# A change to a kernel

A Trainium2 kernel in Tile. Each change is traced through the code before it is run; then its result is given, and at the end why.

## The inputs

From the reference program:

~~~python
D_MODEL = 1024
BATCH = 1
SEQ = 512
DEPTH = 1
HEAD_DIM = 64
A_HEADS = 6
A_BRANCHES = ((128, 1), (512, 4), (2048, 16))
B_HEADS = 4
B_KEY_DIM = 32
B_VAL_DIM = 64
B_GATE_RANK = 16
B_GATE_TAU = 16.0
B_CHUNK = 16
C_HEADS = 6
C_BLOCK = 256
C_TOPK = 3
C_QCHUNK = 16
REL_BUCKETS = 32
REL_MAX_DIST = 2048
D_FF = 4 * D_MODEL
EPS = 1e-6
NEG_INF = -1e30
A_WIDTH = A_HEADS * HEAD_DIM
B_QK = B_HEADS * B_KEY_DIM
B_WIDTH = B_HEADS * B_VAL_DIM
C_WIDTH = C_HEADS * HEAD_DIM
MIX_WIDTH = A_WIDTH + B_WIDTH + C_WIDTH
IN_SIZES = (A_WIDTH, A_WIDTH, A_WIDTH, B_QK, B_QK, B_WIDTH, B_WIDTH, B_GATE_RANK, C_WIDTH, C_WIDTH, C_WIDTH)
IN_WIDTH = sum(IN_SIZES)
kernel_name = "hybrid_dilated_gla_moba_block"
_drawn_inputs = setup_inputs
def setup_inputs(seed: int = 0) -> dict:
    key = jax.random.key(seed)
    ks = jax.random.split(key, 14)
    f32 = jnp.float32
    nrm = lambda k, shape, s: (jax.random.normal(k, shape, f32) * s)
    return {
        "x": nrm(ks[0], (BATCH, SEQ, D_MODEL), 1.0),
        "norm1_w": 1.0 + nrm(ks[1], (DEPTH, D_MODEL), 0.02),
        "w_in": nrm(ks[2], (DEPTH, D_MODEL, IN_WIDTH), D_MODEL ** -0.5),
        "gla_w_a2": nrm(ks[3], (DEPTH, B_GATE_RANK, B_QK), B_GATE_RANK ** -0.5),
        "gla_b_a": nrm(ks[4], (DEPTH, B_QK), 0.1),
        "gla_norm_w": 1.0 + nrm(ks[5], (DEPTH, B_WIDTH), 0.02),
        "w_out": nrm(ks[6], (DEPTH, MIX_WIDTH, D_MODEL), MIX_WIDTH ** -0.5),
        "norm2_w": 1.0 + nrm(ks[7], (DEPTH, D_MODEL), 0.02),
        "w_ff1": nrm(ks[8], (DEPTH, D_MODEL, D_FF), D_MODEL ** -0.5),
        "w_ff2": nrm(ks[9], (DEPTH, D_FF, D_MODEL), D_FF ** -0.5),
        "rel_bias": nrm(ks[10], (REL_BUCKETS, A_HEADS + C_HEADS), 0.2),
        "final_norm_w": 1.0 + nrm(ks[11], (D_MODEL,), 0.02),
    }
def setup_inputs(seed=0):
    import zlib
    import numpy as np
    out = dict(_drawn_inputs(seed))
    spreads = {}
    factors = {'norm1_w': 3.58,
     'gla_b_a': 4.015,
     'gla_norm_w': 8.0,
     'norm2_w': 10.307,
     'final_norm_w': 8.026,
     'rel_bias': 3.944}
    for name, (base, spread) in spreads.items():
        noise = np.random.default_rng([zlib.crc32(name.encode()), seed]).standard_normal(out[name].shape)
        drawn = base * np.exp(spread * noise) if base else spread * noise
        out[name] = __import__('jax').numpy.asarray(drawn.astype(out[name].dtype))
    for name, factor in factors.items():
        out[name] = (out[name] * factor).astype(out[name].dtype)
    return out
~~~

## The kernel

This version passes the check below. Parts that the changes do not touch are left out, as marked.

~~~python
import math
from contextlib import ExitStack
import numpy as np
import concourse.bass as bass
import concourse.tile as tile
from concourse import mybir
from concourse._compat import with_exitstack
F32 = mybir.dt.float32
F32R = mybir.dt.float32r
I32 = mybir.dt.int32
AF = mybir.ActivationFunctionType
OP = mybir.AluOpType
AX = mybir.AxisListType
S = 512
D = 1024
KT = D // 128
NT = S // 128
NB = S // 128
EPS = 1e-6
BIG = 1e30
LEVELS = (64, 32, 16, 8, 4, 2, 1)
KBS = ((2,), (1, 3), (0,))
KO = (0, 1, 3, 4, 2, 5, 6, 7)
TAU = 1.0 / 16.0
LC, LT, LW, LN, WARM = 1.0, 0.5, 1.0, 0.0, 9
BIGS, SLOTS, WPAIRS, SCRATCH = 43, 22, 5, 2048
NC = 5
# ... lines 28 to 38 stand in the diff
    def __init__(self, eng, method, args, kw):
        self.eng, self.method, self.args, self.kw = eng, method, args, kw
        self.out = args[0]
        self.part = 128 if method == "dma_start" else args[0].shape[0]
        outs = [args[0]]
        inner = [a for a in list(args[1:]) + [v for k, v in kw.items() if k != "accum_out"] if isinstance(a, bass.AP)]
        if kw.get("accum_op") is not None:
            inner.append(args[0])
        if kw.get("accum_out") is not None:
            outs.append(kw["accum_out"])
        if method == "tensor_tensor_reduce":
            outs.append(inner.pop())
        self.outs = [part_name(o) for o in outs]
        self.ins = [part_name(a) for a in inner]
        n = 1
        for c in args[0].shape[1:]:
            n *= c
        if eng == "tensor":
            wide, long = inner[-1].dtype == F32, max(n, 250) / 2400
            if method != "matmul":
                self.cost = 0.109
            elif wide and inner[-1].shape[0] == 32:
                self.cost = 0.061
            elif wide:
                self.cost = n / 1200 if args[0].shape[0] == 64 else 0.002 + max(n / 600, 0.21)
            else:
                self.cost = 0.0135 + long
        elif eng == "scalar":
            few = sum(a.shape[-1] == 1 and n > 4 for a in inner) + ("accum_out" in kw)
            self.cost = 0.09 + n / 1200 + 0.093 * few
        elif eng == "vector":
# ... lines 70 to 73 left out
            rate = 2.1 if method == "tensor_tensor_scan" or method == "copy_predicated" and args[0].shape[-1] < 4 else rate
            self.cost = 0.075 + n * rate / 1000 + 0.06 * sum(a.shape[-1] == 1 and n > 4 for a in inner)
        elif eng == "gpsimd":
            self.cost = 0.15 + n * (0.9 if method == "memset" else 2.1) / 1000
        if method == "dma_start":
            self.cost = 0.06 if eng != "gpsimd" else 1.0 if "accum_op" in kw else 0.6
            self.size = 4 * n * args[0].shape[0] * (2 if "accum_op" in kw else 1)
# ... lines 81 to 89 left out
PE, ACT, DVE, POOL, SP = (Engine(n) for n in ("tensor", "scalar", "vector", "gpsimd", "sync"))
class Plan:
    LAT = 0.12
    def __init__(self, nc, resources):
        self.nc = nc
        self.part = dict(scalar=128, vector=128)
        self.clock = dict(tensor=0.0, scalar=0.0, vector=0.0, gpsimd=0.0, sync=0.0, dge=0.0, dma=0.0)
        self.ready = {}
        self.done = {}
        self.free = {k: [0.0] * n for k, n in resources.items()}
        self.streams = []
        self.now = 0.0
    def spawn(self, gen, prio=0):
        self.streams.append(dict(gen=gen, prio=prio, item=None, at=self.now, sent=None, n=len(self.streams)))
    def fire(self, key, t=None):
        self.done[key] = self.now if t is None else t
    def give(self, res):
        self.free[res].append(self.now)
    def start(self, op, at):
        shift = 0.12 * (op.eng in self.part and min(op.part, self.part[op.eng]) < 128)
        return max([self.clock[op.eng] + shift, at] + [self.ready.get(n, 0.0) for n in op.ins])
    def issue(self, op, at):
# ... lines 112 to 116 left out
        if op.method == "dma_start":
            self.clock["dge"] = max(self.clock["dge"], t) + 0.47
            self.clock["dma"] = max(self.clock["dma"], self.clock["dge"] + 0.65) + op.size / 360e3 * (1 + 0.3 * ("turn" in op.outs[0] + op.ins[0]))
            end = self.clock["dma"] + (ZL if op.outs[0][:2] == "zt" else 3.0 if op.outs[0][:2] == "wl" else 0.9 if op.eng != "gpsimd" or "accum_op" in op.kw else PL)
        for n in op.outs:
            self.ready[n] = max(self.ready.get(n, 0.0), end + self.LAT)
        return end
    def best(self, st):
        def end(o):
            return self.start(o, st["at"]) + o.cost + st["item"].late.get(o.eng, 0.0)
        return min(st["item"].ops, key=end) if isinstance(st["item"], Any) else st["item"]
    def run(self):
        while self.streams:
            cand, moved = None, False
            for st in list(self.streams):
                while True:
                    if st["item"] is None:
                        try:
                            moved = True
                            self.now = st["sent"] if st["sent"] is not None else st["at"]
# ... lines 137 to 141 left out
                    if isinstance(it, tuple):
# ... lines 143 to 145 left out
                        elif kind == "wait":
# ... lines 147 to 156 left out
                        continue
# ... lines 158 to 160 left out
                    if cand is None or (t, st["prio"], st["n"]) < cand[:3]:
                        cand = (t, st["prio"], st["n"], st, o)
                    break
            if cand is None:
                if moved:
                    continue
# ... lines 167 to 169 left out
            t, _, _, st, o = cand
# ... lines 171 to 175 left out
def hybrid_block_kernel(ctx: ExitStack, tc: tile.TileContext, x0_d, xT_d, x_d, w0_d, wv_d, wqk_d, w1_d, w2_d,
# ... lines 177 to 184 left out
    BANKS = dict(mm=2, s=2, pt=2, o=1, g=1)
    plan = Plan(nc, dict(BANKS, raw=3, w=WPAIRS, big=BIGS, raw1=9, raw2=8, part=5, lev=4, cnt=1, few=1))
    spawn, fire, give = plan.spawn, plan.fire, plan.give
    late = dict(copy=LC, tt=LT)
    def slot(name, dt=F32, shape=(128, 512)):
        return sp.tile(list(shape), dt, name=name, tag="slot", bufs=SLOTS)
    def big(name, dt=F32, shape=(128, 1024)):
        return wp.tile(list(shape), dt, name=name, tag="big", bufs=BIGS)
    def small(name, shape):
        return sp.tile(list(shape), F32, name=name, tag="small_" + "_".join(map(str, shape)), bufs=16 if shape[1] <= 2 else 8 if shape[1] == 4 else 3)
    def bank(tag, name):
        return ps.tile([128, 512], F32, name=name, tag=tag, bufs=BANKS[tag])
    def f32(ap):
        return ap.bitcast(F32)
    def copy(out, src):
        return Any(ACT.activation(out, src, AF.Copy), DVE.tensor_copy(out, src), late=dict(vector=late["copy"]))
    def tt(out, a, b, op, dve=None):
        return Any(DVE.tensor_tensor(out, a, b, op=op), POOL.tensor_tensor(out, a, b, op=op),
                   late=dict(vector=late["tt"] if dve is None else dve))
# ... lines 204 to 226 left out
    for _ in range(2):
# ... lines 228 to 234 left out
    for _ in range(8):
# ... lines 236 to 240 left out
    def piece(key, src, n=1024):
        pieces.append((key, src, n))
    def fetch():
        for key, src, n in pieces[1:]:
# ... lines 245 to 256 left out
            raw = raws[key] = big("wraw")
            yield SP.dma_start(raw[:, :n], src)
            fire(("raw", key))
    def parts(key, src, n=1024, dram=None):
# ... lines 261 to 263 left out
        hi = big("wh", F32R)
        lo = big("wl", F32R)
# ... lines 266 to 281 left out
        yield POOL.dma_start(lo, dram, accum_op=OP.add)
# ... lines 283 to 287 left out
    def cut():
        for key, src, n in pieces:
            if key[0] in ("x", "x3"):
                continue
            yield ("wait", ("raw", key))
# ... lines 293 to 342 left out
    def sums1(u):
# ... lines 344 to 352 left out
        if u < 2:
            yield ("wait", ("yr", 2, 1) if u == 0 else ("yr", 1, 1))
# ... lines 355 to 364 left out
        yield DVE.tensor_tensor(a21, a11, a21, op=OP.add)
        fire(("B1", u, 4))
        yield DVE.tensor_tensor(a11, s1, a11, op=OP.add)
        fire(("B1", u, 2))
        yield ("wait", ("cut1", u, 3))
        yield DVE.tensor_tensor(a12, a12, a11, op=OP.add)
# ... lines 371 to 375 left out
        for _ in range((0, 0, 1, 1, 1, 1, 1)[n] if u == 0 else (0, 0, 1, 0, 1, 2, 1)[n]):
            give("big")
        for _ in range((0, 0, 1, 1, 1, 1, 1)[n] if u == 0 else (0, 0, 0, 0, 1, 2, 1)[n]):
            give("raw1")
    quads = {}
    def fetch2():
        yield ("wait", ("cut1", 1, 3))
        for c in range(1, NC):
            last = c == NC - 1
            B[c] = {}
            for ns, q in (((0,), (0, 0)), ((4, 2) if last else (4, 2, 6), (1, 1)), ((1,), (1, 0)), ((6,), (1, 1)), ((3,), (0, 1)), ((5,), (1, 1))):
                if ns == (6,) and not last:
                    continue
                ts = []
# ... lines 390 to 402 left out
    def sums2(c, ns):
        def added(ts, q):
            for ip in range(2):
                yield POOL.dma_start(ts[ip], w2_d[c, q[0], q[1], ip], accum_op=OP.add)
        ts = B[c][ns[0]]
# ... lines 408 to 446 left out
        for ip in range(2):
# ... lines 448 to 451 left out
        for ip in range(2):
# ... lines 453 to 458 left out
        for ip in range(2):
# ... lines 460 to 463 left out
        for ip in range(2):
# ... lines 465 to 468 left out
    B = {}
# ... lines 470 to 497 left out
    def scaled_x(k):
        if k == 0:
# ... lines 500 to 505 left out
            yield ("wait", ("wh", ("0", 0)))
# ... lines 507 to 516 left out
        yield ACT.activation(xh[k], xT[k], AF.Copy, scale=nw[:, 0, k:k + 1])
# ... lines 518 to 525 left out
        yield DVE.tensor_tensor(ssx, ssx, sq, op=OP.add)
        fire(("ssx", k))
    def newton(y, m, t):
        yield DVE.tensor_tensor(t, y, y, op=OP.mult)
        yield DVE.scalar_tensor_tensor(t, t, -0.5, m, op0=OP.mult, op1=OP.mult)
        yield DVE.scalar_tensor_tensor(y, t, 1.5, y, op0=OP.add, op1=OP.mult)
    def rsqrt(y, m, t):
        yield ACT.activation(y, m, AF.Ln)
        yield ACT.activation(y, y, AF.Exp, scale=-0.5)
# ... lines 535 to 545 left out
        yield POOL.dma_start(gw, bass.AP(tensor=gw_d.tensor, offset=gw_d.offset, ap=[[0, 128], [1, 256]]))
# ... lines 547 to 568 left out
        yield DVE.tensor_tensor(dl, diag, f32(dh), op=OP.subtract)
# ... lines 570 to 573 left out
        yield [PE.matmul(rps, ones, d, start=(d is dh), stop=(d is dl)) for d in (dh, dl)]
# ... lines 575 to 605 left out
    hs = [{} for _ in range(NC)]
    def halves(c, f):
        j, ip, i = f // 4, f // 2 % 2, f % 2
        if (j, ip) not in hs[c]:
# ... lines 610 to 614 left out
    def mix_out(k, src, res, p=None):
# ... lines 616 to 633 left out
    def first():
        for k in range(KT):
            yield ("wait", ("xh", k) if k else "xh00")
            yield ("wait", ("wh", ("0", k)))
            wh, wl = loaded.pop(("0", k))
# ... lines 639 to 653 left out
    def gla():
# ... lines 655 to 672 left out
        yield PE.matmul(zps, wa2, alT, start=True, stop=True)
        ab = slot("ab")
        la = slot("la")
        yield ACT.activation(ab, zps, AF.Abs, bias=bav)
        yield DVE.tensor_scalar(la, zps, bav, 0.0, op0=OP.add, op1=OP.min)
# ... lines 678 to 680 left out
        yield DVE.tensor_tensor(kB, acc_k, R, op=OP.mult)
# ... lines 682 to 685 left out
        yield ACT.activation(ab, ab, AF.Exp, scale=-1.0)
        yield ACT.activation(ab, ab, AF.Ln, bias=1.0)
        yield DVE.tensor_tensor(la, la, ab, op=OP.subtract)
        b = slot("b")
        yield DVE.tensor_tensor_scan(b, smask, la, 0.0, op0=OP.mult, op1=OP.add)
        fire("b")
        attn = []
        for _ in range(2):
# ... lines 694 to 701 left out
        for l0 in range(0, len(LEVELS), 2):
# ... lines 703 to 718 left out
            if len(pair) == 1:
# ... lines 720 to 726 left out
                ops += [PE.matmul(up, kend[:, n * 128:(n + 1) * 128], vB[n // 2][:, n % 2, :], start=(n % 2 == 0), stop=True,
                                  skip_group_check=True) for n, up in enumerate(ups)]
# ... lines 729 to 770 left out
        for _ in range(3):
# ... lines 772 to 816 left out
        yield ACT.activation(ek, ek, AF.Exp, scale=TAU)
        yield DVE.tensor_tensor(ek, kB, ek, op=OP.mult)
# ... lines 819 to 821 left out
        yield ACT.activation(eq, b, AF.Exp, scale=TAU)
        yield DVE.tensor_tensor(eq, qB, eq, op=OP.mult)
        qk = slot("qk")
        yield DVE.tensor_tensor(qk, qB, kB, op=OP.mult)
# ... lines 826 to 840 left out
    def attention(e):
# ... lines 842 to 846 left out
        for p in range(6):
# ... lines 848 to 884 left out
            for kbs in KBS:
# ... lines 886 to 888 left out
                pt = bank("pt", "ptp")
# ... lines 890 to 899 left out
    def values():
        for ps_ in ((0, 1), (2, 3), (4, 5)):
# ... lines 902 to 914 left out
            for p, po in zip(ps_, pos):
# ... lines 916 to 923 left out
                for kbs in () if p in XP else KBS:
                    th = [st.pop(("th", p, e, kbs))[0] for e in range(2)]
                    n = 0
                    for kb in kbs:
                        w_ = slice(n, n + 512 - 128 * kb)
                        n = w_.stop
                        for e in range(2):
# ... lines 931 to 933 left out
                            ops.append(PE.matmul(po[rows, 128 * kb:], v, th[e][:, w_], start=(kb == 2), stop=(kb == 0),
                                                 skip_group_check=True))
# ... lines 936 to 945 left out
        yield ACT.activation(P, P, AF.Exp, bias=mn, scale=-1.0, accum_out=z[:, key[2]:key[2] + 1])
# ... lines 947 to 963 left out
    def moved(p, e, P):
# ... lines 965 to 973 left out
        both = ("turned", p) in plan.done
# ... lines 975 to 1001 left out
    def dense(acc, w, ah, al, first, last, ks=range(8), cols=slice(0, 512), k0=0):
        wh, wl = w
        ks = list(ks)
        for i, k in enumerate(ks):
            w_ = slice((k0 + i) * 128, (k0 + i + 1) * 128)
            yield [PE.matmul(acc, ww[:, w_], xx[:, cols], start=(first and i + j == 0),
                             stop=(last and i == len(ks) - 1 and j == 2))
                   for j, (ww, xx) in enumerate(((wh, ah[k]), (wh, al[k]), (wl, ah[k])))]
    def v_out(g, t, acc):
        n = 512 if g else 256
        v = vS[g, t] = vT[(g, t - t % 2) if g else (0, 0)][:, t % (2 if g else 4)]
        yield ACT.activation(v, acc[:, :n], AF.Copy, scale=rstd[:, t:t + 1])
        fire(("v", g, t))
        if not g:
            sg, rg = (x[:, t % 2] for x in gates[t // 2])
            yield ACT.activation(rg, acc[:, n:], AF.Copy, scale=nrstd[:, t:t + 1])
        give("mm")
# ... lines 1019 to 1021 left out
        yield [DVE.tensor_scalar(sg, rg, 80.0, None, op0=OP.min), DVE.tensor_tensor(rg, rg, gw, op=OP.mult)]
# ... lines 1023 to 1025 left out
    def v_proj(g):
        if not gates:
            gates.extend(tuple(slot(x, shape=(128, 2, 256)) for x in ("sg", "rg")) for _ in range(2))
        hl = []
        for c in range(4):
            yield ("wait", ("w", ("v", g, c)))
            hl.append(loaded.pop(("v", g, c)))
        for t in range(NT):
            yield ("take", "mm")
            acc = bank("mm", "vps")
            ts = slice(t * 128, (t + 1) * 128)
            for k in range(KT):
                wh, wl = hl[k // 2]
                w_ = slice((k % 2) * 512, (k % 2) * 512 + 512)
                yield [PE.matmul(acc, xx[:, ts], ww[:, w_], start=(k + j == 0), stop=(k == 7 and j == 2))
                       for j, (xx, ww) in enumerate(((xh[k], wh), (xl[k], wh), (xh[k], wl)))]
# ... lines 1042 to 1051 left out
            if t % (2 if g else 4) == 0:
                yield ("take", "big")
                vT[g, t] = big("v", shape=(128, 2, 512) if g else (128, 4, 256))
                if t:
                    fire("vT")
            spawn(v_out(g, t, acc), 0.5)
    def q_out(p, acc):
        yield ("wait", "R")
        tq = slot("tq")
        rv = bass.AP(tensor=acc.tensor, offset=acc.offset + 127, ap=[acc.ap[0], [128, NB], [-1, 128]])
        yield DVE.tensor_tensor(tq.rearrange("p (n l) -> p n l", l=128), rv,
                                Rn8.rearrange("p (n l) -> p n l", l=128), op=OP.mult)
        give("mm")
# ... lines 1065 to 1070 left out
        yield DVE.tensor_tensor(q2[0][64:128], tq[0:64], f32(q2[0][0:64]), op=OP.subtract)
        yield DVE.tensor_tensor(q2[1][0:64], tq[64:128], f32(q2[1][64:128]), op=OP.subtract)
        fire(("q", p))
    def k_out(p, acc):
        tk = slot("tk")
        yield DVE.tensor_tensor(tk, acc, R, op=OP.mult)
        give("mm")
# ... lines 1078 to 1087 left out
        yield DVE.tensor_tensor(kl[0][0:64], tk[0:64], f32(k2[0][0:64]), op=OP.subtract)
        yield DVE.tensor_tensor(kl[1][64:128], tk[64:128], f32(k2[1][64:128]), op=OP.subtract)
# ... lines 1090 to 1092 left out
    klz = [big("klz", F32R, (128, 2, 512)) for _ in range(3)]
    klz = [[k[:, e] for e in range(2)] for k in klz]
    for _ in range(3):
        plan.free["big"].pop()
    def qk_proj(p):
        for i, out in enumerate((q_out, k_out)):
            yield ("wait", ("w", ("qk", p, i)))
            yield ("take", "mm")
            acc = bank("mm", "qkps")
            yield from dense(acc, loaded.pop(("qk", p, i)), xh, xl, True, True)
            give_w()
            spawn(out(p, acc), 0.5)
    gates = []
    def gate(i):
# ... lines 1107 to 1109 left out
        y, d = (slot(x, shape=(128, 2, 256)) for x in ("y", "d"))
        yield ACT.activation(sg, sg, AF.Exp)
        yield ACT.activation(y, sg, AF.Ln, bias=1.0)
        yield ACT.activation(y, y, AF.Exp, scale=-1.0)
        yield [DVE.scalar_tensor_tensor(d, sg, 1.0, y, op0=OP.add, op1=OP.mult),
               DVE.scalar_tensor_tensor(d, d, -2.0, y, op0=OP.add, op1=OP.mult),
               DVE.tensor_tensor(rg, d, rg, op=OP.mult)]
        G.append(rg.rearrange("p t c -> p (t c)"))
# ... lines 1118 to 1120 left out
    yq = {}
    ssq = {}
    def square_sum(t, half):
        q = small("ssq", (128, 1))
        yield ACT.activation(slot("junk"), x3[t, half], AF.Square, accum_out=q)
        if t in ssq:
            yield DVE.scalar_tensor_tensor(ssq[t], q, 1.0 / D, ssq[t], op0=OP.mult, op1=OP.add)
            fire(("ssq", t))
        else:
            ssq[t] = small("m", (128, 1))
            yield DVE.tensor_scalar(ssq[t], q, 1.0 / D, EPS, op0=OP.mult, op1=OP.add)
    def inv_rms(t):
# ... lines 1133 to 1137 left out
        yield DVE.scalar_tensor_tensor(tmp, y, m, y, op0=OP.mult, op1=OP.mult)
        yield DVE.scalar_tensor_tensor(y, tmp, -3.0, y, op0=OP.add, op1=OP.mult)
        st["inv", t] = y
    def x2_out(t, half):
        both = t in ssq
        yield from square_sum(t, half)
        if both:
# ... lines 1145 to 1147 left out
            y0 = [slot("y0") for _ in range(2)]
            yield [DVE.scalar_tensor_tensor(y0[hf], x3[t, hf], y, st["nw2"][:, hf * 512:hf * 512 + 512], op0=OP.mult, op1=OP.mult)
                   for hf in range(2)]
            scaled.append(t)
            if len(scaled) == NT:
                give("big")
            for hf in range(2):
                spawn(y_out(t, hf, y0[hf]), 0)
    def load_nw():
        yield ("wait", ("values", 4))
        yield ("take", "big")
        st["nw2"] = t = big("nw2")
        yield SP.dma_start(t, bass.AP(tensor=nw2_d.tensor, offset=nw2_d.offset, ap=[[0, 128], [1, 1024]]))
        yield ACT.activation(t, t, AF.Copy, scale=-0.5)
        nc.scalar.preload_act_table_set("abs_reciprocal_sqrt_and_small")
        plan.clock["scalar"] += 1.3
        fire("nw2")
    scaled = []
    def y_out(t, half, y0):
        r = (("pt", "pt"), ("o", "g"))[t % 2][half]
        yield ("take", r)
        pt = bank(r, "yps")
# ... lines 1170 to 1206 stand in the diff
                yield ("wait", ("y", t, half))
            U[n] = yq[half, j][:2]
            fire(("U", n))
        yield ("wait", ("yq", 1, 0))
        for q in ((0, 0, 1), (3, 1, 1), (5, 1, 0)):
            spawn(whole(*q), 2)
        for t in range(2):
            yield ("wait", ("yr", t, 0))
        r11, r12, r21, r22 = (yq[q][-1] for q in ((0, 1), (0, 0), (1, 1), (1, 0)))
        yield ("take", "big")
        t1 = big("yt", shape=(128, 4, 256))
        yield DVE.tensor_tensor(t1, r12, r11, op=OP.subtract)
        give("big")
        yield from split(1, t1)
        for t in range(2):
            yield ("wait", ("yr", t, 1))
        yield DVE.tensor_tensor(t1, r22, t1, op=OP.subtract)
        yield from split(2, t1)
        yield DVE.tensor_tensor(r22, r12, r22, op=OP.subtract)
        give("big")
        yield from split(4, r22)
        give("big")
        yield DVE.tensor_tensor(r21, r21, t1, op=OP.subtract)
# ... lines 1230 to 1233 left out
    def square(h, key):
        yield Any(ACT.activation(h, h, AF.Square), DVE.tensor_tensor(h, h, h, op=OP.mult), late=dict(vector=1.0))
        fire(("hq", *key))
    def a_parts(c):
        def new(name, dt=F32):
            return slot(name, dt, (128, 2, 256))
        def split(n, src, sign=1):
            for ip in range(2):
                yield ("take", "part")
                hi, lo = new("Ah", F32R), new("Al", F32R)
                if sign > 0:
                    yield ACT.activation(hi, src[ip], AF.Copy)
                    yield DVE.tensor_tensor(lo, src[ip], f32(hi), op=OP.subtract)
                else:
                    yield ACT.activation(hi, src[ip], AF.Copy, scale=-1.0)
                    yield DVE.scalar_tensor_tensor(lo, src[ip], -1.0, f32(hi), op0=OP.mult, op1=OP.subtract)
                A[c, n, ip] = (hi, lo)
                fire(("A", c, n, ip))
        def quad(j, half):
            return [hs[c][j, ip][:, half] for ip in range(2)]
# ... lines 1254 to 1260 left out
        def ready(j, half):
            for ip in range(2):
                if c:
                    yield ("wait", ("hq", c, j, ip, half))
# ... lines 1265 to 1283 left out
        s3 = yield from made("s3", q00, q01, OP.subtract)
# ... lines 1285 to 1297 left out
        s1 = yield from made("s1", q01, q11, OP.subtract if c else OP.add)
        s2 = yield from made("s2", s1, q00, OP.subtract)
# ... lines 1300 to 1305 left out
        if not c:
            yield from split(1, q10)
            s4 = yield from made("s4", q10, s2, OP.subtract)
        else:
# ... lines 1310 to 1312 left out
            for ip in range(2):
                yield DVE.scalar_tensor_tensor(s4[ip], q10[ip], -1.0, s2[ip], op0=OP.mult, op1=OP.subtract)
# ... lines 1315 to 1321 left out
    def tag(c, b):
        return (dict(X="mm", Y="s", W="s") if not c else dict(X="s", Y="mm", W="pt") if c < NC - 1 else dict(X="s", Y="pt", W="mm"))[b]
    def add(c, i, q, accs, cols=(slice(0, 512),)):
        n, b_, _, targets = products(c)[i]
        for blk, half, sign in targets:
            t = 2 * blk + q
            if not c:
                yield ("wait", ("x3", t, half))
            if c == NC - 1 and n != 5:
                yield ("prio", 1.3 + i + 2 * (n == 4))
            if c and n == 0:
                yield ("take", tag(c, "Y"))
                bks[c]["Y", q] = [bank(tag(c, "Y"), "f2Y")]
                yield ACT.activation(bks[c]["Y", q][0], accs[0], AF.Copy)
                continue
            for acc, cs in zip(accs, cols):
                a, x = acc[:, :cs.stop - cs.start], x3[t, half][:, cs]
                yield DVE.tensor_tensor(x, a, x, op=OP.add) if sign > 0 else DVE.tensor_tensor(x, x, a, op=OP.subtract)
            if c in (0, NC - 1) and not any((blk, half) == g[:2] for p in products(c)[i + 1:] for g in p[3]):
                if not c:
                    spawn(x2_out(t, half), 0)
                else:
                    spawn(square_sum(t, half), 0)
                    spawn(weighted(t, half), 9)
        if not any(p[1] == b_ and not p[2] for p in products(c)[i + 1:]):
            give(tag(c, b_))
        fire(("add", c, b_, q))
    def tail(bk):
        ys = {}
        def total(t, acc, cs=slice(0, 512)):
            yield DVE.tensor_tensor(x3[t, 1][:, cs], x3[t, 1][:, cs], acc, op=OP.subtract)
        def squares(t, cs=slice(0, 512)):
            q = st["q", t] = small("ssq", (128, 1))
            yield ACT.activation(slot("junk")[:, cs], x3[t, 1][:, cs], AF.Square, accum_out=q)
        def mean(t):
            yield DVE.scalar_tensor_tensor(ssq[t], st.pop(("q", t)), 1.0 / D, ssq[t], op0=OP.mult, op1=OP.add)
# ... lines 1358 to 1360 left out
        def root(t):
            y, tmp = ys[t], small("tmp", (128, 1))
            yield DVE.scalar_tensor_tensor(tmp, y, ssq[t], y, op0=OP.mult, op1=OP.mult)
            yield DVE.scalar_tensor_tensor(y, tmp, -3.0, y, op0=OP.add, op1=OP.mult)
        def rows(t):
            return slice(t * 128, (t + 1) * 128)
        def second(t, cs=slice(0, 512), src=None):
            n, fs = cs.stop - cs.start, slice(512 + cs.start, 512 + cs.stop)
            of = slot("of")[:, :n]
            x_, f_ = (x3[t, 1][:, cs], fw[:, fs]) if src is None else (src, st["fwn"])
            yield DVE.scalar_tensor_tensor(of, x_, ys[t], f_, op0=OP.mult, op1=OP.mult)
            yield SP.dma_start(out_d[rows(t), fs], of)
        def first_half(t, eng, dma=SP):
            xw = st.pop(("xw", t))
            yield (ACT.activation(xw, xw, AF.Copy, scale=ys[t]) if eng is ACT else
                   eng.tensor_scalar(xw, xw, ys[t], None, op0=OP.mult))
            yield dma.dma_start(out_d[rows(t), :512], xw)
        c, one, two = NC - 1, slice(0, 256), slice(256, 512)
        yield ("wait", ("sum", c, 3, 0, 0))
        X = [bk["X", q][0] for q in range(2)]
        yield from total(2, X[0])
        fire(("add", c, "X", 0))
# ... lines 1383 to 1387 left out
        yield from total(3, X[1])
        yield from total(1, X[1][:, two], two)
        fire(("add", c, "X", 1))
        yield from squares(3)
        yield ("wait", "f2V")
        V = bk["X", 1][1][:, one]
        yield ACT.activation(V, x3[1, 1][:, two], AF.Copy, scale=-1.0)
# ... lines 1395 to 1401 left out
        yield from total(0, X[0])
# ... lines 1403 to 1408 left out
        yield from total(1, X[1][:, one], one)
# ... lines 1410 to 1417 left out
        yield ACT.activation(slot("junk")[:, one], V, AF.Square, scale=D ** -0.5, accum_out=q)
        yield DVE.tensor_tensor(ssq[1], q, ssq[1], op=OP.add)
        yield from estimate(1)
        yield from root(1)
        yield from second(1, two, V)
        yield ("wait", ("xw", 0))
        yield from first_half(0, ACT)
        yield ("wait", ("xw", 1))
        yield from first_half(1, ACT, ACT)
        yield from second(1, one)
    def weighted(t, half):
        yield ("wait", "fw")
        yield ("wait", ("w", ("2", NC - 1, 5, 1)))
        if "last w" not in st:
            st["last w"] = small("lw", (128, 1))
            yield POOL.tensor_copy(st["last w"], f32(loaded["2", NC - 1, 5, 1][1][:, :1]))
        st["xw", t] = xw = slot("xw")
        yield POOL.tensor_tensor(xw, x3[t, half], fw[:, half * 512:half * 512 + 512], op=OP.mult)
        fire(("xw", t))
    fw = None
    def load_fw():
        nonlocal fw
        yield ("wait", ("cut2", NC - 1, 1))
        yield ("take", "big")
        fw = big("fw")
        yield SP.dma_start(fw, bass.AP(tensor=fw_d.tensor, offset=fw_d.offset, ap=[[0, 128], [1, 1024]]))
        yield ACT.activation(fw, fw, AF.Copy, scale=-0.5)
# ... lines 1445 to 1453 stand in the diff
                if (j, ip) not in hs[c]:
                    yield ("take", "big")
                    hs[c][j, ip] = big("h", F32, (128, 2, 2, 256))
                h = hs[c][j, ip][:, half].rearrange("p a b -> p (a b)")
                if part is None:
                    yield ACT.activation(h, acc, AF.Relu)
                else:
                    yield DVE.tensor_tensor(h, acc, part, op=OP.add if ip or not half else OP.subtract)
                if r:
                    give(r)
                else:
                    fire(("uy", u, n))
                if part is not None:
# ... lines 1467 to 1478 stand in the diff
                yield ACT.activation(t, bk["Z" if n == 1 and not u else "VWV"[n]], AF.Copy)
                fire(("uy", u, n))
                if not u and n == 1:
                    give(tag1(u, "Z"))
                if not u and n == 2:
                    yield ("wait", ("uy", u, 1))
                    yield DVE.tensor_tensor(t, t, kept[1], op=OP.add)
                    yield from total(0, 0, bk["W"], t, tag1(u, "W"))
            elif n == 3:
                yield ("wait", ("uy", u, 0))
                yield from total(0, 1, bk["X"], kept.get(0), tag1(u, "X"))
            elif n == 4:
                yield from total(1, 0, bk["V"], kept[1], None)
            elif n == 5:
                yield from total(0, 0, bk["W"], kept[2], tag1(u, "W"))
            else:
                yield from total(1, 1, bk["V"], None, tag1(u, "V"))
        def units(u):
            bks, kepts = ({u: {}, u + 1: {}} for _ in range(2))
            for u, n in paired(u):
                bk, kept = bks[u], kepts[u]
                b_, new, after = (("V", True, None), ("W", True, None), ("V", False, 0), ("X", True, None),
                                  ("V", False, 2), ("W", False, 1), ("V", False, 4))[n]
                if not u and b_ == "W":
                    b_, new, after = ("W" if n == 5 else "Z"), True, None
                yield ("wait", ("w", ("1", u, n)))
                yield ("wait", ("U", n))
                if n == 3 and u > 1:
# ... lines 1507 to 1525 stand in the diff
            yield from units(u)
            if u == 6:
                for _ in range(6):
                    give("part")
            yield from ff2(u // 2 + 1)
    bks = {}
    def ff2(c):
            bk = bks[c] = {}
            if c == NC - 1:
                spawn(tail(bk), -3)
            for o, (n, b_, new, _) in enumerate(products(c)):
                if c and n == 1:
                    new = False
                for q in range(2):
                    if new:
                        yield ("take", tag(c, b_))
                        bk[b_, q] = [bank(tag(c, b_), "f2" + b_)]
                end = c == NC - 1 and n in (2, 3, 5)
                if end and n == 5:
                    yield ("take", "o")
                    bk[b_, 1].append(bank("o", "f2V"))
                    fire("f2V")
                halves = (slice(0, 256), slice(256, 512))
                one = (slice(0, 512),)
                cut_ = {q: halves if len(bk[b_, q]) == 2 else one for q in range(2)}
                steps = [(ip, i, q, (j,)) for q in range(2) for j in range(len(cut_[q])) for ip in range(2) for i in range(2)] if end or not c or n in (2, 3, 5) else [
                    (ip, i, q, range(len(cut_[q]))) for ip in range(2) for i in range(2) for q in range(2)]
                seen = {}
                for ip, i, q, js in steps:
# ... lines 1555 to 1557 left out
                    wh, wl = loaded["2", c, n, ip]
                    ts = slice(q * 128, q * 128 + 128)
                    m = seen[q, js[0]] = seen.get((q, js[0]), -1) + 1
                    if not new and m + js[0] == 0:
                        k_ = ("add", c, "X" if n == 1 else b_, q)
# ... lines 1563 to 1567 left out
                    for h_ in js:
                        cs = cut_[q][h_]
                        ws = slice(i * 512 + cs.start, i * 512 + cs.stop)
                        yield [PE.matmul(bk[b_, q][h_][:, :cs.stop - cs.start], aa[:, i, ts], ww[:, ws], start=(new and m + j == 0),
                                         stop=(m == 3 and j == 2), skip_group_check=True)
                               for j, (aa, ww) in enumerate(((ah, wh), (al, wh), (ah, wl)))]
# ... lines 1574 to 1582 left out
                    elif m == 3:
                        spawn(add(c, o, q, [bk[b_, q][h_] for h_ in js], [cut_[q][h_] for h_ in js]), -1 if end else 1 if c else 0)
# ... lines 1585 to 1605 left out
    for half in range(2):
        for t in range(NT):
            piece(("x3", t, half), x_d[t * 128:(t + 1) * 128, half * 512:half * 512 + 512])
    def first_x():
        for i, cs in enumerate((slice(0, 272), slice(272, 528))):
# ... lines 1611 to 1623 left out
    def start():
        key, src, n = pieces[0]
        yield ("take", "raw")
        yield ("take", "big")
        raw = raws[key] = big("wraw")
        yield ACT.dma_start(raw[:, :n], src)
        fire(("raw", key))
# ... lines 1631 to 1634 left out
        for t, _ in zr:
            yield POOL.memset(t, 0.0)
        yield ("take", "mm")
        warm = bank("mm", "warm")
        for _ in range(WARM):
            yield PE.matmul(warm[:, :128], f32(ones), f32(ones), start=True, stop=True)
        give("mm")
# ... lines 1642 to 1670 left out
def _constants():
# ... lines 1672 to 1691 left out
    for li, L in enumerate(LEVELS):
# ... lines 1693 to 1696 left out
def kernel(x, norm1_w, w_in, gla_w_a2, gla_b_a, gla_norm_w, w_out, norm2_w, w_ff1, w_ff2, rel_bias, final_norm_w):
# ... lines 1698 to 1704 left out
    aq, ak, av, bq, bk, bv, br, ba, cq, ck, cv = np.split(
# ... lines 1706 to 1727 left out
    for name, arr in ins.items():
        arr = np.ascontiguousarray(arr)
        arrays[f"in_{name}"] = arr
        args.append(nc.dram_tensor(f"in_{name}", arr.shape, mybir.dt.from_np(arr.dtype), kind="ExternalInput").ap())
    args.append(nc.dram_tensor("out_0", (512, 1024), F32, kind="ExternalOutput").ap())
# ... lines 1733 to 1736 left out
~~~

## The check

Each version is built for the chip and then run in the instruction-level simulator with its race detector on. The run must end, and the outputs must be finite and agree with the reference within bounds. A version can fail by a data race, a semaphore race, a deadlock, NaN or inf, wrong values, a read of memory that it has not written, or a refusal by the build. The simulator fills memory that was never written with NaN and refuses most reads of bytes that still belong to an earlier tile. Tile gives a tile its slot at its first write; tiles of one tag take their slots in the order in which the code first writes them, while other ready work may be reordered; a deadlock over slots is found when the kernel is built. The race detector takes semaphore waits and drains, with what follows from them, as order. Queue order serves between TensorE's matmuls and transposes, except in the row-tile case below; on another engine it does not order a compute instruction's write after an earlier compute instruction's read, whatever the distance. It also counts as data races, when nothing orders them, two engines on one PSUM bank and 32-partition quadrant, reads included; two matmuls from different row tiles of one tiling mode into one bank and quadrant; and two Pool instructions in which different Q7 cores both read or both write the same 16 partitions, the cores being counted from each operand's start partition. A wait on an engine's compute instruction covers its earlier compute instructions. Most reads of SBUF or PSUM bytes last written under another tensor's name are refused, padding included.

## Change 1, to the kernel above

~~~diff
--- before.py
+++ after.py
@@ -28,11 +28,14 @@
 ZL, PL = 4.5, 3.2
 XP = (0, 1, 2, 3, 4)
 NH = 4
+MERGED = {3: range(2, 8), 6: range(2, 6)}
 def part_name(ap):
     name = ap.tensor.name
     if name[:2] in ("xh", "xl"):
         return f"{name}:{ap.offset // 512 % 2}"
-    if name[:2] in ("yh", "yl", "yr"):
+    if name[:2] in ("yh", "Uh"):
+        return f"{name}:{ap.offset // 128 % 4}"
+    if name[:2] in ("yr", "ya", "yl"):
         return f"{name}:{ap.offset // 128 % 2}"
     return name
 class Op:
@@ -1170,37 +1173,46 @@
         yield [PE.transpose(pt[:, i * 128:(i + 1) * 128], y0[:, i * 128:(i + 1) * 128], ident) for i in range(4)]
         src = pt.rearrange("p (k c) -> p k c", k=4)
         yield ("wait", ("yq", half, t // 2))
-        *split_, raw = (x[:, :, t % 2 * 128:t % 2 * 128 + 128] for x in yq[half, t // 2])
+        *split_, raw = yq[half, t // 2]
+        ts = slice(t % 2 * 128, t % 2 * 128 + 128)
         if split_:
-            hi, lo = split_
-            if half == t // 2:
-                yield ACT.activation(hi, src, AF.Copy)
-                yield DVE.tensor_tensor(lo, src, f32(hi), op=OP.subtract)
-            else:
-                yield ACT.activation(hi, src, AF.Copy, scale=-1.0)
-                yield DVE.scalar_tensor_tensor(lo, src, -1.0, f32(hi), op0=OP.mult, op1=OP.subtract)
+            wide = len(split_[0].shape) == 4 and split_[0].shape[1] == 2
+            for src_, hi, lo in ([(src[:, 2 * s_:2 * s_ + 2], y[:, :, 0, ts], y[:, :, 1, ts]) for s_, y in enumerate(split_)] if wide else
+                                 [(src, split_[0][:, :, ts], split_[1][:, :, ts])]):
+                if half == t // 2:
+                    yield ACT.activation(hi, src_, AF.Copy)
+                    yield DVE.tensor_tensor(lo, src_, f32(hi), op=OP.subtract)
+                else:
+                    yield ACT.activation(hi, src_, AF.Copy, scale=-1.0)
+                    yield DVE.scalar_tensor_tensor(lo, src_, -1.0, f32(hi), op0=OP.mult, op1=OP.subtract)
             fire(("y", t, half))
-        yield ACT.activation(raw, src, AF.Copy)
+        yield ACT.activation(raw[:, :, ts], src, AF.Copy)
         give(r)
         fire(("yr", t, half))
     def y_tiles():
         yield ("wait", ("values", 4))
         for j in (1, 0):
             for kh in range(2):
-                kinds = (("yh", F32R), ("yl", F32R), ("yr", F32))[2 * (kh == j == 0):]
+                kinds = (("yh", "yh") if {(0, 1): 0, (1, 1): 3, (1, 0): 5}.get((kh, j)) in MERGED else ("ya", "yl")) * (kh + j > 0) + ("yr",)
                 for _ in kinds:
                     yield ("take", "big")
-                yq[kh, j] = [big(n, d, (128, 4, 256)) for n, d in kinds]
+                yq[kh, j] = [big(n, F32R, (128, 2, 2, 256)) if n == "yh" else big(n, F32 if n == "yr" else F32R, (128, 4, 256)) for n in kinds]
                 fire(("yq", kh, j))
     U = {}
     def y_sums():
         def split(n, src):
             yield ("take", "big")
             yield ("take", "big")
-            hi, lo = big("Uh", F32R, (128, 4, 256)), big("Ul", F32R, (128, 4, 256))
-            yield ACT.activation(hi, src, AF.Copy)
-            yield DVE.tensor_tensor(lo, src, f32(hi), op=OP.subtract)
-            U[n] = (hi, lo)
+            if n not in MERGED:
+                U[n] = hi, lo = big("Ua", F32R, (128, 4, 256)), big("Ul", F32R, (128, 4, 256))
+                yield ACT.activation(hi, src, AF.Copy)
+                yield DVE.tensor_tensor(lo, src, f32(hi), op=OP.subtract)
+                fire(("U", n))
+                return
+            U[n] = [big("Uh", F32R, (128, 2, 2, 256)) for _ in range(2)]
+            for s_, t in enumerate(U[n]):
+                yield ACT.activation(t[:, :, 0], src[:, 2 * s_:2 * s_ + 2], AF.Copy)
+                yield DVE.tensor_tensor(t[:, :, 1], src[:, 2 * s_:2 * s_ + 2], f32(t[:, :, 0]), op=OP.subtract)
             fire(("U", n))
         def whole(n, half, j):
             for t in (2 * j, 2 * j + 1):
@@ -1445,9 +1457,78 @@
         st["fwn"] = slot("fwn")[:, :256]
         yield ACT.activation(st["fwn"], fw[:, 768:], AF.Copy, scale=-1.0)
         fire("fw")
+    def merged(u):
+        return [n for n, us in MERGED.items() if u in us]
     def ffn():
         def tag1(u, b_):
-            return dict(V="mm", W="o", X="g")[b_] if u > 1 else dict(V=("s", "mm"), W="og", X=("s", "mm"), Z="s")[b_][u]
+            wide = dict(V=6, W=5, X=3).get(b_) in merged(u)
+            return dict(V=(("mm", "mm"), ("o", "g"))[u % 2] if wide else ("mm",), W=("pt", "pt")[:1 + wide], X=("s", "s")[:1 + wide])[b_] if u > 1 else dict(V=("s", "mm"), W="og", X=("s", "mm"), Z="s")[b_][u]
+        def wide_out(u, n, bk, kept):
+            c, j = u // 2 + 1, u % 2
+            def block(ip, half):
+                if (j, ip) not in hs[c]:
+                    yield ("take", "big")
+                    hs[c][j, ip] = big("h", F32, (128, 2, 2, 256))
+                return hs[c][j, ip][:, half]
+            def regions(h, accs, m):
+                if len(accs) == 1:
+                    return [(h.rearrange("p a b -> p (a b)"), accs[0])] * (not m)
+                return [(h[:, i], a[:, m * 256:m * 256 + 256]) for i, a in enumerate(accs)]
+            def moved_in(h, accs):
+                for o, a in regions(h, accs, 0):
+                    yield ACT.activation(o, a, AF.Copy)
+                yield from added(h, accs, (1,))
+            def added(h, accs, parts_=(0, 1), src=None):
+                ms = [m for m in parts_ if not m or any(x in seen for x in merged(u))]
+                for m in ms:
+                    for (o, a), (s_, _) in zip(regions(h, accs, m), regions(h if m or src is None else src, accs, m)):
+                        yield DVE.tensor_tensor(o, a, s_, op=OP.add)
+            def freed(b_):
+                for r in tag1(u, b_):
+                    give(r)
+            def finish(h, ip, half):
+                f = h.rearrange("p a b -> p (a b)")
+                yield ACT.activation(f, f, AF.Relu, scale=1.0 if ip or half else -1.0)
+                yield from square(f, (c, j, ip, half))
+            if n == 0:
+                rs = tag1(u, "X")
+                bk["X"] = []
+                for i, r in enumerate(rs):
+                    yield ("take", r)
+                    bk["X"].append(bank(r, "f1X"))
+                xs, vs = bk["X"], bk["V"]
+                both = 0 in merged(u)
+                if len(xs) == len(vs):
+                    pairs_ = [(x, v) if both or len(xs) == 1 else (x[:, :256], v[:, :256]) for x, v in zip(xs, vs)]
+                elif len(xs) == 1:
+                    pairs_ = [(xs[0][:, i * 256:i * 256 + 256], vs[i][:, :256]) for i in range(2)]
+                else:
+                    pairs_ = [(xs[i][:, :256], vs[0][:, i * 256:i * 256 + 256]) for i in range(2)]
+                for x, v in pairs_:
+                    yield ACT.activation(x, v, AF.Copy, scale=-1.0)
+                fire(("uy", u, n))
+                return
+            ip, half = {1: (1, 0), 2: (0, 0), 3: (0, 1), 4: (1, 0), 5: (0, 0), 6: (1, 1)}[n]
+            b_ = "?WVXVWV"[n]
+            seen = [x for x in dict(V=(0, 2, 4, 6), W=(1, 5), X=(0, 3))[b_] if x <= n]
+            h = slot("up", shape=(128, 2, 256)) if n < 3 else (yield from block(ip, half))
+            if n < 3:
+                kept[n] = h
+            if n in (4, 5):
+                yield ("wait", ("uy", u, n - 3))
+                yield from added(h, bk[b_], src=kept[n - 3])
+            elif n in (3, 6) and not any(x in seen for x in merged(u)) and len(bk[b_]) == 1:
+                yield ACT.activation(h.rearrange("p a b -> p (a b)"), bk[b_][0], AF.Relu)
+                freed(b_)
+                yield from square(h.rearrange("p a b -> p (a b)"), (c, j, ip, half))
+                return
+            else:
+                yield from moved_in(h, bk[b_])
+            fire(("uy", u, n))
+            if n in (3, 5, 6):
+                freed(b_)
+            if n > 2:
+                yield from finish(h, ip, half)
         def unit_out(u, n, bk, kept):
             c, j = u // 2 + 1, u % 2
             def total(ip, half, acc, part, r):
@@ -1467,12 +1548,6 @@
                     yield ACT.activation(h, h, AF.Relu, scale=1.0 if ip or half else -1.0)
                 yield from square(h, (c, j, ip, half))
             if n == 5 and not u:
-                return
-            if n == 0 and u > 1:
-                yield ("take", tag1(u, "X"))
-                bk["X"] = bank(tag1(u, "X"), "f1X")
-                yield ACT.activation(bk["X"], bk["V"], AF.Copy, scale=-1.0)
-                fire(("uy", u, n))
                 return
             if n < 3:
                 t = kept[n] = slot("up")
@@ -1507,19 +1582,30 @@
                     new, after = False, 0
                 if new:
                     r = tag1(u, b_)
-                    yield ("take", r)
-                    bk[b_] = bank(r, "f1" + b_)
+                    for x in (r,) if u < 2 else r:
+                        yield ("take", x)
+                    bk[b_] = bank(r, "f1" + b_) if u < 2 else [bank(x, "f1" + b_) for x in r]
                 if after is not None:
                     yield ("wait", ("uy", u, after))
                 wh, wl = loaded["1", u, n]
-                uh, ul = U[n]
                 for i in range(2):
                     for k in range(4):
                         w_ = slice(k * 256 + i * 128, k * 256 + i * 128 + 128)
-                        yield [PE.matmul(bk[b_][:, i * 256:i * 256 + 256], ww[:, w_], xx[:, k], start=(new and i + k + m == 0),
+                        uh, ul = (U[n][k // 2][:, k % 2, m] if n in MERGED else U[n][m][:, k] for m in range(2))
+                        if n in merged(u):
+                            both = U[n][k // 2][:, k % 2].rearrange("p a b -> p (a b)")
+                            yield [PE.matmul(bk[b_][i], wh[:, w_], both, start=(new and k == 0), stop=(k == 3), skip_group_check=True),
+                                   PE.matmul(bk[b_][i][:, :256], wl[:, w_], uh, start=False, stop=(k == 3), skip_group_check=True)]
+                            continue
+                        single = u < 2 or len(bk[b_]) == 1
+                        acc = (bk[b_] if u < 2 else bk[b_][0])[:, i * 256:i * 256 + 256] if single else bk[b_][i][:, :256]
+                        yield [PE.matmul(acc, ww[:, w_], xx, start=(new and i * single + k + m == 0),
                                          stop=(k == 3 and m == 2), skip_group_check=True)
                                for m, (ww, xx) in enumerate(((wh, uh), (wh, ul), (wl, uh)))]
                 give_w()
+                if u > 1:
+                    spawn(wide_out(u, n, bk, kept), 1)
+                    continue
                 spawn(unit_out(u, n, bk, kept), 1)
         for u in range(0, 8, 2):
             spawn(a_parts(u // 2 + 1), 2)
~~~

### Trace

1. The hunks in order.
 - `MERGED` and `part_name`: units 2 to 7 merge product 3, units 2 to 5 merge product 6, and the scheduling names change.
 - `y_out`, `y_tiles`, `split`: merged operands become two `[128, 2, 2, 256]` F32R tiles, hi and lo side by side. Tag "big".
 - `tag1`: returns tuples of PSUM tags for u > 1.
 - `wide_out`: a new evacuation for u > 1.
 - `unit_out`: loses its `n == 0 and u > 1` branch, which seeded X.
 - `units`: takes lists of banks, and for merged products issues 512-column matmuls plus a 256-column one.

2. `y_tiles` shapes. (kh, j) = (0, 1) maps to 0, which is not in `MERGED`, so it gets ya, yl, yr. (1, 1) maps to 3, so it gets yh, yh, yr. (1, 0) maps to 5, so it gets ya, yl, yr. (0, 0) multiplies by `(kh + j > 0)` = 0 and keeps yr only. Each pair occupies two "big" slots, as before. In `y_out` the list for (1, 1) has a 4-D first member with `shape[1] == 2`, so `wide` is true. `src[:, 0:2]` is [128, 2, 128], and `y[:, :, 0, ts]` is [128, 2, 128]. The shapes agree, and each of the `ts` values 0:128 and 128:256 is filled before the `("y", t, half)` of its own t fires. The ya path matches the old one. Every merged operand byte has a writer.

3. `split(n, src)`. For n = 1, 2, 4 it keeps hi and lo. For a merged n it would fill t[:, :, 0] and t[:, :, 1] for both s_. The call for 6 is in left-out lines; its shape follows the same code. Units 0 and 1 read `U[n][k // 2][:, k % 2, m]`: at k = 3 that is tile 1, row 1, hi or lo, [128, 256]. For unmerged n, `U[n][m][:, k]` gives the same. This indexing is consistent.

4. `tag1` for u > 1. u = 2: V = ("mm", "mm"), W = ("pt",), X = ("s", "s"). u = 3: V = ("o", "g"), W = ("pt",), X = ("s", "s"). u = 6 and 7: V = ("mm",), W = ("pt",), X = ("s", "s"). With BANKS mm = 2, s = 2, pt = 2, o = 1, g = 1, units 2 and 3 together fit if X passes from one to the other. Can X pass? `freed` for n = 3 gives both s back once its reads are queued, and n = 3 waits only on `("uy", u, 0)`. The order from `paired` is in left-out lines; nothing printed shows a cycle.

5. V bank in u = 2, product 0. `new` is True and `len(bk[b_])` is 2, so `single` is False, `acc = bk["V"][i][:, :256]`, and `start = (new and 0 + k + m == 0)`, true once for each i. The Trainium skill's PSUM page says a first matmul clears the written bits of the whole 2 KiB bank, and matmuls then set the bits of the columns they write. So in both V banks columns 256:512 have clear bits. Products 2 and 4 write `:256` only. Product 6 then issues `both` (512 columns) with start False: columns 0:256 add, columns 256:512 overwrite at k = 0 and add at k = 1 to 3. `moved_in` for n = 6 adds half 1 to half 0. V is sound.

6. X bank in u = 2. `wide_out` for n = 0 takes two "s" banks. `both = 0 in merged(2)`; `merged(2)` is [3, 6], so `both` is False. `len(xs) == len(vs) == 2`, so the pairs are `(x[:, :256], v[:, :256])`, and the seed `ACT.activation(x, v, AF.Copy, scale=-1.0)` writes columns 0:256 of each bank only. The removed branch had written all of `bk["X"]`.

7. Who writes columns 256:512 of X before product 3? In `units`, `if n == 3 and u > 1:` sets `new, after = False, 0`. The merged matmul is `PE.matmul(bk[b_][i], wh[:, w_], both, start=(new and k == 0), ...)`, hence start False at k = 0, over all 512 columns. No start matmul ever touches this X tile, unlike V. So the upper half depends on the bits left by the bank's previous user.

8. Which bits are those? The "s" pool has two slots. Before `units(2)`, the same generator ran `ff2(1)`, where `tag(1, "X")` is "s". Its accumulators `bk[b_, q]` for q = 0 and 1 are one bank each, and `cut_` is `one`, columns 0:512, since a second bank is appended only for `end`. Those matmuls set the bits in all 512 columns of both banks. The page says ScalarE writes neither set nor clear bits, and that a matmul without the first flag adds where the bit is set. The seed in columns 0:256 itself needs set bits: were they clear, product 3 would overwrite -V there. One bit state cannot be right for the seed and also clear above unless something wrote only half the bank after a start, and no such write stands in the printed lines.

9. Consequence at u = 2, n = 3, i = 0, k = 0: columns 0:256 compute -V + wh·hi, as intended. Columns 256:512 compute (what `ff2(1)` left) + wh·lo. The accumulate reads bytes still holding an earlier tile ("f2X") under the new tile "f1X". Afterwards `moved_in` copies half 0 and `added(h, accs, (1,))` adds half 1, because 3 is in `merged(u)`, so the leftover enters h. Relu and square carry it into the output.

10. Later trips. u = 3: the s banks hold unit 2's lo sums in 256:512, bits still set, and the same leftover is added. u = 6: V is one bank, `pairs_` is `(xs[i][:, :256], vs[0][:, i*256:...])`, so again only the lower halves are seeded. All six units 2 to 7 meet the fault.

11. Other additions. In `added` each DVE instruction reads one PSUM operand, `a`, with the other in SBUF, which is legal. The seed copy is ACT PSUM to PSUM in fp32, legal. W, a single bank with `len(accs) == 1`, returns regions only for m = 0, which is right; `kept[1]` and `kept[2]` are awaited through `("uy", u, n - 3)`. `freed` returns X at 3, W at 5, V at 6. These close.

12. Weighing. The unseeded upper half of X is certain on every schedule, and first met at unit 2, product 3. A simulator that refuses reads of an earlier tile's bytes would stop at that accumulating matmul; if accumulation is not counted as such a read, the same fault would surface as wrong values. The forecast is a read of another tile's data, with wrong values as the next possibility.

Verdict before the run: it reads memory that it has not written, or goes out of bounds (chance of passing: 12 in 100).

### Result

The version read memory that it had not written, or went out of bounds.

~~~text
RuntimeError: Attempt to read data for psum tensor f1X_3727 (id: 148) accessed memory that's potentially conflicting with
  - f2X_3369 (line 199, id: 139)
~~~

## Trying a fix

Steps 6 to 9 found it: `f1X_3727` is the new X bank, `f2X_3369` the `ff2` bank under its unseeded columns 256:512. A repair must zero those columns in the seed branch, where a start flag would discard -V; V has its own starts.

~~~diff
--- before.py
+++ after.py
@@ -1507,4 +1507,7 @@
                 for x, v in pairs_:
                     yield ACT.activation(x, v, AF.Copy, scale=-1.0)
+                if len(xs) == 2 and not both:
+                    for x, (_, v) in zip(xs, pairs_):
+                        yield ACT.activation(x[:, 256:], v, AF.Copy, scale=0.0)
                 fire(("uy", u, n))
                 return
~~~

Every byte of both X banks is now written under `f1X` before product 3, and zero is right whether a written bit is set or clear. V is finite, so the product with 0.0 is zero. The two added ACT instructions shift the planned order, which could expose a slot deadlock on the "s" tag; left-out lines could hide another fault. Neither outweighs the direct cure. Chance of passing: 79 in 100.

The patched version passed the check.

The run confirms that zeros in columns 256:512 of both X banks close the refused read, and that the two added ACT instructions bring no slot deadlock; the patched version was not run on a chip. It cures the fault and keeps the merge of product 3 whole. The price is two ACT copies for each of units 2 to 7 before `("uy", u, n)` fires. The try's "must" is too strong: with this repair the zeros have to be in place before product 3, but VectorE could write them as well, or they could be written at another point before it; and with product 3 left unmerged no zeros would be needed. No run tested the other hunks alone.

## Why change 1 failed

The rule is on the Trainium skill's PSUM page: a matmul without the first flag adds where an earlier matmul set the bit, and ScalarE writes leave the bits alone, so 0 is the only seed right in either bit state. Before the change, the removed branch copied all of `bk["V"]` into all of `bk["X"]`. The -V seed still needs set bits. On a chip (not run), leftover f2X sums would enter h.

The trace in hindsight. The forecast was right, by the right cause; steps 6 and 7 decide it and hold. Recounted: two banks of 512 columns, 256 seeded in each, six units affected.

Step 4's "waits only on" is too strong: `units` also waits on `("w", ("1", u, n))` and `("U", n)` before product 3. The result speaks to step 12's doubt, whether accumulation counts as a read: a read was refused, likely the accumulation's, before any comparison of values. It also bears out step 8's previous tenant, and the patched version's pass fits the set bits that step 8 asks for under the seed. Step 4's slot order rests on the left-out `paired`, and so does step 10's claim that unit 3 finds unit 2's lo sums. Step 3 rests on the left-out call for product 6.

To carry over. When a matmul that accumulates onto an engine-written PSUM seed is widened, check that each column the matmul now names either has a seed that is 0 or has its written bit set under it, or has its written bit cleared by a start matmul of the same tile in that bank and quadrant, as in the upper halves of V. Unseeded columns in a bank where this tile has no start matmul hold the bank's earlier tile, and the matmul adds to it where the bits are set.
